# A change to a kernel

A Trainium2 kernel in Tile. Each change is traced through the code before it is run; then its result is given, and at the end why.

## The inputs

From the reference program:

~~~python
D_MODEL = 2048
BATCH = 1
SEQ = 256
DEPTH = 2
EXPAND = 2
D_INNER = EXPAND * D_MODEL
PLE_DIM = 256
N_MIXERS = 2
POOL_WINDOWS = (2, 4, 8, 16)
N_POOL_GROUPS = len(POOL_WINDOWS)
POOL_GROUP_DIM = D_INNER // N_POOL_GROUPS
LRU_HEADS = 16
LRU_BLOCK = D_INNER // LRU_HEADS
CONV_WIDTH = 4
LRU_C = 8.0
RMS_EPS = 1e-6
N_POOL_LAYERS = (DEPTH + 1) // 2
N_LRU_LAYERS = DEPTH // 2
MLA_HEADS = 8
MLA_NOPE = 128
MLA_ROPE = 64
MLA_QK = MLA_NOPE + MLA_ROPE
MLA_V = 128
MLA_Q_RANK = 512
MLA_KV_RANK = 512
MLA_WIDTH = MLA_HEADS * MLA_V
ROPE_THETA = 10000.0
Q_BLOCK = 128
SGU_GROUPS = 8
SGU_CHUNK = 128
SGU_WIDTH = 1024
SGU_GROUP_DIM = SGU_WIDTH // SGU_GROUPS
GLA_HEADS = 4
GLA_DK = 128
GLA_DV = 256
GLA_GATE_RANK = 16
GLA_TAU = 16.0
GLA_CHUNK = 128
GLA_WIDTH = GLA_HEADS * GLA_DV
N_BRANCH = 3
BRANCH_WIDTH = 1024
EPS = 1e-6
IN_COLS = sum(IN_SIZES)
IN_SPLITS = tuple(int(c) for c in np.cumsum(IN_SIZES)[:-1])
_drawn_inputs = setup_inputs
def setup_inputs(seed=0):
    out = dict(first_inputs(seed))
    for name, value in second_inputs(seed + 1).items():
        if name != "x":
            out[name + "_2"] = value
    return out
def setup_inputs(seed=0):
    import zlib
    import numpy as np
    out = dict(_drawn_inputs(seed))
    spreads = {}
    factors = {'conv_b': 3.203,
     'lru_ba': 8.0,
     'lru_bx': 8.0,
     'g_ple_in': 3.72,
     'norm_g_2': 8.0,
     'mla_cq_norm_2': 8.0,
     'mla_ckv_norm_2': 8.0,
     'mla_w_uq_2': 3.654,
     'mla_q_norm_2': 8.0,
     'mla_k_norm_2': 8.0,
     'sgu_v_norm_2': 8.0,
     'sgu_b_s_2': 8.0,
     'gla_w_a2_2': 5.455,
     'gla_b_a_2': 8.0,
     'gla_o_norm_2': 8.0}
    for name, (base, spread) in spreads.items():
        noise = np.random.default_rng([zlib.crc32(name.encode()), seed]).standard_normal(out[name].shape)
        drawn = base * np.exp(spread * noise) if base else spread * noise
        out[name] = __import__('jax').numpy.asarray(drawn.astype(out[name].dtype))
    for name, factor in factors.items():
        out[name] = (out[name] * factor).astype(out[name].dtype)
    return out
~~~

## The kernel

This version passes the check below. Parts that the changes do not touch are left out, as marked.

~~~python
import math
from collections import deque
import numpy as np
import concourse.bass as bass
import concourse.tile as tile
from concourse import mybir
F32 = mybir.dt.float32
F32R = mybir.dt.float32r
I32 = mybir.dt.int32
U8 = mybir.dt.uint8
AF = mybir.ActivationFunctionType
ALU = mybir.AluOpType
AX = mybir.AxisListType
PSUM = bass.MemoryType.PSUM
P = 128
S = 256
NT = S // P
D = 2048
KD = D // P
E = 4096
KE = E // P
CH = 512
# ... lines 23 to 57 left out
    band = np.zeros((4, P, 384), np.float32)
# ... lines 59 to 73 left out
class Gemm:
    def __init__(self, lhs, pieces, evac, width=CH, pre=None, kind="x", tag=""):
        self.lhs, self.pieces, self.evac, self.width = lhs, pieces, evac, width
        self.pre, self.kind, self.tag = pre, kind, tag
class Net:
    NBIG = 7
    RAW, SPL = 4, 3
# ... lines 81 to 88 left out
    def name(self, s):
        self.n += 1
        return f"{s}_{self.n}"
# ... lines 92 to 97 left out
    def tmp(self, shape, dtype, tag, bufs=None):
        bufs = bufs or self.BUFS.get(tag, 1)
        return self.tp.tile(shape, dtype, tag=tag, name=self.name(tag), bufs=bufs)
# ... lines 101 to 106 left out
    def act(self, out, in_, func=AF.Identity, scale=1.0, bias=0.0, accum=None):
        kw = {} if accum is None else {"accum_out": accum}
        self.nc.scalar.activation(out, in_, func, bias=bias, scale=scale, **kw)
    def stt(self, out, in0, scalar, in1, op0, op1):
        self.nc.vector.scalar_tensor_tensor(out=out, in0=in0, scalar=scalar, in1=in1, op0=op0, op1=op1)
# ... lines 112 to 124 left out
    def rsqrt(self, ss, mean, eps=EPS):
        n = ss.shape[-1]
        v, r, t = self.small([P, n]), self.small([P, n]), self.small([P, n])
        V = self.nc.vector
# ... lines 129 to 132 left out
        for _ in range(3):
            self.tt(t, r, r, ALU.mult)
            self.tt(t, t, v, ALU.mult)
            self.stt(r, t, 1.5, r, ALU.subtract, ALU.mult)
# ... lines 137 to 141 left out
    def add(self, item):
        self.plan.append(item)
    def w_pieces(self, w, nk, c0, width=CH, step=2):
        out = []
        for k0 in range(0, nk, step):
            ks = min(step, nk - k0)
            src = w[k0 * P:(k0 + ks) * P, c0:c0 + width].rearrange("(k p) n -> p k n", p=P)
            out.append((list(range(k0, k0 + ks)), [ks, width], [(None, src)]))
        return out
    def load_raw(self, j):
        kts, shape, dmas = self.wlist[j]
        t = self.wp.tile([P] + shape, F32, tag="raw", name=self.name("raw"), bufs=self.RAW)
# ... lines 154 to 157 left out
        self.raw[j] = t
    def split(self, j):
        _, shape, _ = self.wlist[j]
        r = self.raw.pop(j)
        hi = self.wp.tile([P] + shape, F32R, tag="whi", name=self.name("whi"), bufs=self.SPL)
        lo = self.wp.tile([P] + shape, F32R, tag="wlo", name=self.name("wlo"), bufs=self.SPL)
        with self.tc.high_priority(offset=self.SPLIT_PRIO):
            self.nc.scalar.copy(hi, r)
            self.tt(lo, r, hi.bitcast(F32), ALU.subtract)
        self.wsp[j] = (hi, lo)
# ... lines 168 to 178 left out
    def task(self, gen):
        self.bg.append(gen)
        return gen
    def step(self, n=1):
        for _ in range(n):
# ... lines 184 to 192 left out
    def run(self):
        self.wlist = [p for it in self.plan if isinstance(it, Gemm) for p in it.pieces]
        self.raw, self.wsp = {}, {}
# ... lines 196 to 198 left out
        for it in self.plan:
            if not isinstance(it, Gemm):
                it()
                continue
            ps = [self.psa.tile([P, CH], F32, tag="acc", name=self.name("acc")) for _ in range(2)]
            np_ = len(it.pieces)
            for i, (kts, shape, _) in enumerate(it.pieces):
                self.cur = (it.tag, i)
                self.ensure(j + self.SPL - 1)
                if it.pre:
                    it.pre(i)
                hi, lo = self.wsp.pop(j)
                j += 1
                if it.kind == "x":
                    for t in range(NT):
                        for q, kt in enumerate(kts):
                            xh, xl = it.lhs(kt)[t]
                            first = i == 0 and q == 0
                            last = i == np_ - 1 and q == len(kts) - 1
                            for x_, w_, st_, sp_ in ((xh, hi, first, False), (xh, lo, False, False),
                                                     (xl, hi, False, last)):
                                self.mm(ps[t][:, :it.width], x_, w_[:, q, :], st_, sp_)
                else:
                    it.lhs(ps, hi, lo)
                if i < np_ - 1:
                    self.step(self.rate if it.kind == "x" else 0)
            it.evac(ps)
            self.step(self.rate)
        self.drain()
    def x_to_hT(self, gcols, hi, lo, pairs):
        for j in pairs:
            ps = self.trp([P, 2, S])
            for kk in range(2):
                kt = 2 * j + kk
                for t in range(NT):
                    self.transpose(ps[:, kk, t * P:(t + 1) * P], self.x[:, t, kt * P:(kt + 1) * P])
            for kk in range(2):
                kt = 2 * j + kk
                g = gcols[:, kt:kt + 1]
                self.act(hi[:, kt, :], ps[:, kk, :], scale=g)
                self.stt(lo[:, kt, :], ps[:, kk, :], g, hi[:, kt, :].bitcast(F32), ALU.mult, ALU.subtract)
    def hT_pre(self, gcols, st):
        def pre(i):
            if i == 0:
                self.x_to_hT(gcols, st["hi"], st["lo"], [0, 1])
            elif i + 1 < KD // 2:
                self.x_to_hT(gcols, st["hi"], st["lo"], [i + 1])
        return pre
    def hT_alloc(self, st):
        st["hi"], st["hib"] = self.big(F32R, [KD, S])
        st["lo"], st["lob"] = self.big(F32R, [KD, S])
    def hT_free(self, st):
        self.release(st["hib"])
        self.release(st["lob"])
    @staticmethod
    def lhs_of(st):
        def f(kt):
            return [(st["hi"][:, kt, t * P:(t + 1) * P], st["lo"][:, kt, t * P:(t + 1) * P]) for t in range(NT)]
        return f
    def x_stats(self, st):
# ... lines 259 to 266 left out
        self.keep_rstd(st, self.rsqrt(s2, 1.0 / D))
# ... lines 268 to 273 left out
    def y_transposed(self, src, hi, lo):
        pss = []
        for j in range(2):
            ps = self.trp([P, 2, S])
            for kk in range(2):
                for t in range(NT):
                    self.transpose(ps[:, kk, t * P:(t + 1) * P], src(t)[:, (2 * j + kk) * P:(2 * j + kk + 1) * P])
            pss.append(ps)
        for j, ps in enumerate(pss):
            self.nc.scalar.copy(hi[:, 2 * j:2 * j + 2, :], ps)
            self.tt(lo[:, 2 * j:2 * j + 2, :], ps, hi[:, 2 * j:2 * j + 2, :].bitcast(F32), ALU.subtract)
    def build(self, upto=4, first=0):
        tc, nc, a = self.tc, self.nc, self.a
        from contextlib import ExitStack
        with ExitStack() as es:
# ... lines 289 to 297 left out
            self.x = self.cp.tile([P, NT, D], F32, name="x")
# ... lines 299 to 304 left out
            if first:
                self.turn("g1")
                for _ in self.more_params():
# ... lines 308 to 320 left out
        def f():
            if name == self.pname:
                return
            self.pname = name
            if self.tpool is not None:
                self.tpool.__exit__(None, None, None)
            if name == "s0":
                self.fconst.__exit__(None, None, None)
                self.fconst = None
                self.sconst = self.tc.tile_pool(name="sconst", bufs=1, reuse_waits="tile")
                self.scp = self.sconst.__enter__()
            self.tpool = self.tc.tile_pool(name=name, bufs=1, reuse_waits="tile")
            self.tp = self.tpool.__enter__()
        return f
    def prologue(self):
        nc, a = self.nc, self.a
        self.cfs = self.cp.tile([P, FCW], F32, name="cfs")
        nc.sync.dma_start(self.cfs[:, 0:P], a["c_f"][:, 0:P])
        self.pv = {}
        rr = lambda ap: ap.rearrange("(k p) -> k p", p=P)
        rows = {}
        rowt = self.tmp([P, 4, P], F32, "u8")
        def load(idx, parts):
            rows[idx] = rowt[:, len(rows), :]
            r = 0
            for key, src, n in parts:
                (nc.sync if idx == "g1" else nc.gpsimd).dma_start(rows[idx][r:r + n, :], src)
                self.pv[key] = (idx, r, n)
                r += n
        def turn(idx):
            r = max(v[1] + v[2] for v in self.pv.values() if isinstance(v, tuple) and v[0] == idx)
            ps = self.trp([P, P])
            self.transpose(ps[:, :r], rows[idx][:r, :])
            t = (self.cp if idx == "g2" else self.fcp).tile([P, P], F32, name=f"pcol{idx}")
            nc.vector.tensor_copy(t[:, :r], ps[:, :r])
            self.pv[idx] = t
        load("g1", [(f"g_pre{i}", rr(a["g_pre"][i]), KD) for i in range(2)]
             + [(f"g_ple_in{i}", rr(a["g_ple_in"][i]), KD) for i in range(2)])
        self.x_loads = deque()
# ... lines 360 to 364 left out
        load("g2", [(f"norm_g{l}", rr(a["norm_g_2"][l]), KD) for l in range(2)]
# ... lines 366 to 368 left out
        load("g3", [(f"conv{k}", rr(a["conv_w"][0, k]), KE) for k in range(4)])
        load("g4", [("conv_b", rr(a["conv_b"][0]), KE), ("ba", rr(a["lru_ba"][0]), KE),
                    ("bx", rr(a["lru_bx"][0]), KE), ("lam", rr(a["lru_L"][0]), KE)])
        self.nc.sync.dma_start(*self.x_loads.popleft())
        self.turn = turn
    def more_params(self):
        for idx in ("g2", "g3", "g4"):
            self.turn(idx)
            yield
    def pcol(self, key):
        idx, r, n = self.pv[key]
        return self.pv[idx][:, r:r + n]
    def layer_f(self, i):
        a, nc = self.a, self.nc
        st = {}
        def start():
            self.drain()
            self.phase(f"f{i}")()
            self.hT_alloc(st)
            st["y"] = []
            for q in range(4):
                st["y"].append(self.big(F32R, [16, S]))
            self.task(self.x_stats(st))
# ... lines 392 to 398 stand in the diff
        self.add(start)
        first = {"pre": self.hT_pre(self.pcol_lazy(f"g_pre{i}"), st)}
        def g_in(c, evac, tag):
            pre = first.pop("pre", None)
            self.add(Gemm(self.lhs_of(st), self.w_pieces(a["w_in"][i], KD, c * CH), evac, pre=pre, tag=tag))
        if i % 2 == 0:
            self.pool_plan(i, st, g_in)
        else:
            self.lru_plan(i, st, g_in)
        self.out_gate_plan(i, st)
    def pcol_lazy(self, key):
        class L:
            def __getitem__(s, k):
                return self.pcol(key)[k]
        return L()
    def load_p(self, i, st):
# ... lines 415 to 417 left out
        for _ in range(8):
            yield
        pT = self.tmp([P, 2, 2, S], F32R, "u8")
        st["pT"] = [pT[:, h] for h in range(2)]
        ps = self.trp([P, 2, S])
        for kt in range(2):
            for t in range(NT):
                self.transpose(ps[:, kt, t * P:(t + 1) * P], pt[:, t, kt * P:(kt + 1) * P])
        self.act(st["pT"][0], ps)
        self.tt(st["pT"][1], ps, st["pT"][0].bitcast(F32), ALU.subtract)
    def pool_plan(self, i, st, g_in):
# ... lines 429 to 431 left out
        def u_evac(c):
            def f(ps):
                u = self.tmp([P, 2, NT, CH], F32R, "u8")
                for t in range(NT):
                    self.act(u[:, 0, t, :], ps[t], scale=st["r"][t])
                    self.stt(u[:, 1, t, :], ps[t], st["r"][t], u[:, 0, t, :].bitcast(F32), ALU.mult, ALU.subtract)
                ud[c] = u
# ... lines 439 to 445 left out
        def d_task(c):
# ... lines 447 to 451 left out
            for jj in range(2):
                ps = self.trp([P, 2, S])
                for kk in range(2):
                    ct = 2 * jj + kk
                    cs = slice(ct * P, (ct + 1) * P)
                    for h in range(2):
                        self.mm(ps[:, kk, :], u[:, h, 0, cs], b[:, 0:S], h == 0, False)
                    for h in range(2):
                        self.mm(ps[:, kk, P:], u[:, h, 1, cs], b[:, S:], False, h == 1)
                k0 = half * 4 + 2 * jj
                self.nc.scalar.copy(dT[:, 0, k0:k0 + 2, :], ps)
                self.tt(dT[:, 1, k0:k0 + 2, :], ps, dT[:, 0, k0:k0 + 2, :].bitcast(F32), ALU.subtract)
                yield
        def p_evac(c):
            g = c // 2
            def f(ps):
                pb = self.tmp([P, NT, CH], F32, "pb", bufs=2)
                for t in range(NT):
                    inv = self.cf("inv")[:, t * 4 + g:t * 4 + g + 1]
                    self.stt(pb[:, t, :], ps[t], inv, st[("bb", c)], ALU.mult, ALU.add)
                    self.tt(pb[:, t, :], pb[:, t, :], st[("bs", c)], ALU.mult)
                st[("pb", c)] = pb
            return f
        def p_load(c):
            st[("bb", c)] = self.bcast(a["pool_b"][j, c * CH:(c + 1) * CH], tag="bc")
            st[("bs", c)] = self.bcast(a["pool_scale"][j, c * CH:(c + 1) * CH], tag="bc")
        def z_evac(c):
            def f(ps):
                pb = st[("pb", c)]
                for t in range(NT):
                    th = self.tmp([P, CH], F32, "s2")
                    self.act(th, ps[t], AF.Tanh, scale=st["rh"][t])
                    self.stt(th, th, 1.0, ps[t], ALU.add, ALU.mult)
                    self.stt(pb[:, t, :], th, st["rh"][t], pb[:, t, :], ALU.mult, ALU.mult)
# ... lines 486 to 492 stand in the diff
        def U(c):
            g_in(c, u_evac(c), f"U{c}")
            if c % 2 == 0:
                self.add(lambda g=c // 2: band(g))
        def D(c):
            self.add(lambda: self.task(d_task(c)))
        def PZ(c):
            g = c // 2
            def lhs(kt):
                dT = st["dT"]
                return [(dT[:, 0, kt, t * P:(t + 1) * P], dT[:, 1, kt, t * P:(t + 1) * P]) for t in range(NT)]
# ... lines 504 to 510 stand in the diff
                D(2 * g + 2)
                U(2 * g + 3)
                D(2 * g + 3)
                if g < 2:
                    U(2 * g + 4)
                else:
                    pass
        def fin():
            self.release(st["dTb"])
        self.add(fin)
    def y_dst(self, st, c):
        y = st["y"]
        k = (c % 4) * 4
        return y[c // 4][0][:, k:k + 4, :], y[2 + c // 4][0][:, k:k + 4, :]
    def out_gate_plan(self, i, st):
        a, nc = self.a, self.nc
        late = []
        def start():
            self.hT_free(st)
            st["og"], st["ogb"] = self.big(F32, [NT, D])
            st["e"], st["eb"] = self.big(F32, [NT, D])
            st["ss"] = self.small([P, NT * 4])
            self.task(self.load_p(i, st))
        self.add(start)
        for f in st.get("late", ()):
            late.append(f)
        def y_lhs(kt):
            y = st["y"]
            return [(y[kt // 16][0][:, kt % 16, t * P:(t + 1) * P],
                     y[2 + kt // 16][0][:, kt % 16, t * P:(t + 1) * P]) for t in range(NT)]
        def o_evac(c):
            def f(ps):
                cs = slice(c * CH, (c + 1) * CH)
                for t in range(NT):
                    junk = self.tmp([P, CH], F32, "s2")
                    self.act(junk, ps[t], AF.Square, accum=st["ss"][:, t * 4 + c:t * 4 + c + 1])
                    self.tt(st["og"][:, t, cs], ps[t], st[("gp", c)], ALU.mult)
            return f
        def chain(src, key):
            with self.tc.high_priority():
                chain_(src, key)
        def chain_(src, key):
            s2 = self.small([P, NT])
            nc.vector.tensor_reduce(out=s2, in_=st[key].rearrange("p (t c) -> p t c", t=NT), axis=AX.X, op=ALU.add)
            r = self.rsqrt(s2, 1.0 / D)
            for c in range(4):
                cs = slice(c * CH, (c + 1) * CH)
                for t in range(NT):
                    self.stt(self.x[:, t, cs], src[:, t, cs], r[:, t:t + 1], self.x[:, t, cs], ALU.mult, ALU.add)
        for c in range(4):
            def ld(c=c):
                st[("gp", c)] = self.bcast(a["g_post"][i, c * CH:(c + 1) * CH], tag="bc")
            self.add(ld)
            self.add(Gemm(y_lhs, self.w_pieces(a["w_out"][i], KE, c * CH), o_evac(c), tag=f"O{c}"))
        def mid():
            self.drain()
            for f in late:
                f()
            chain(st["og"], "ss")
        self.add(mid)
        def p_lhs(kt):
            return [(st["pT"][0][:, kt, t * P:(t + 1) * P], st["pT"][1][:, kt, t * P:(t + 1) * P]) for t in range(NT)]
        def e_evac(c):
            def f(ps):
                for t in range(NT):
                    self.act(st["e"][:, t, c * CH:(c + 1) * CH], ps[t], scale=0.5)
            return f
        for c in range(4):
            self.add(Gemm(p_lhs, self.w_pieces(a["w_ple"][i], 2, c * CH), e_evac(c), tag=f"E{c}"))
        sg = {}
        def gstart():
            for _, b in st["y"]:
                self.release(b)
            self.hT_alloc(sg)
            self.release(st["ogb"])
            self.task(self.x_stats(sg))
            st["ss2"] = self.small([P, NT * 4])
        self.add(gstart)
        def g_evac(c):
            def f(ps):
                cs = slice(c * CH, (c + 1) * CH)
                e = st["e"]
                for t in range(NT):
                    th = self.tmp([P, CH], F32, "s2")
                    self.act(th, ps[t], AF.Tanh, scale=sg["rh"][t])
                    self.stt(e[:, t, cs], th, 1.0, e[:, t, cs], ALU.add, ALU.mult)
                    self.act(th, e[:, t, cs], AF.Square, accum=st["ss2"][:, t * 4 + c:t * 4 + c + 1])
                    self.tt(e[:, t, cs], e[:, t, cs], st[("go", c)], ALU.mult, eng=nc.gpsimd if c < 3 else None)
            return f
        for c in range(4):
            def ld(c=c):
                st[("go", c)] = self.bcast(a["g_ple_out"][i, c * CH:(c + 1) * CH], tag="bc")
            self.add(ld)
            pre = self.hT_pre(self.pcol_lazy(f"g_ple_in{i}"), sg) if c == 0 else None
            self.add(Gemm(self.lhs_of(sg), self.w_pieces(a["w_ple_gate"][i], KD, c * CH), g_evac(c), pre=pre,
                          tag=f"G{c}"))
        def end():
            self.drain()
            chain(st["e"], "ss2")
            self.hT_free(sg)
            self.release(st["eb"])
        self.add(end)
    def finish(self, gen):
        while gen in self.bg:
            self.step()
    def exp_neg(self, v, n):
        S_ = lambda: self.small([P, n])
        k, r, p = S_(), S_(), S_()
        ki = self.tmp([P, n], I32, "smi", bufs=2)
        self.ts(v, v, 87.0, None, ALU.min, None)
        self.ts(ki, v, 1.4426950408889634, None, ALU.mult, None)
        self.nc.vector.tensor_copy(k, ki)
        self.stt(r, k, -0.693359375, v, ALU.mult, ALU.add)
        self.stt(r, k, 2.12194440e-4, r, ALU.mult, ALU.add)
# ... lines 625 to 632 left out
    def log1p01(self, e, n):
        d, s, s2, p = [self.small([P, n]) for _ in range(4)]
# ... lines 635 to 644 left out
    def lru_prep(self, st):
        lp = self.tmp([P, 4, KE], F32, "lrup")
# ... lines 647 to 649 left out
        v, m = self.small([P, KE]), self.small([P, KE])
        self.stt(v, lam, -1.0, lam, ALU.mult, ALU.max)
        e = self.exp_neg(v, KE)
        yield
        p = self.log1p01(e, KE)
# ... lines 655 to 660 left out
    def lru_plan(self, i, st, g_in):
# ... lines 662 to 664 left out
        def u_evac(c):
            def f(ps):
                u = self.tmp([P, NT, CH], F32, "tok4")
                for t in range(NT):
                    self.act(u[:, t, :], ps[t], scale=st["r"][t])
                us[c] = u
            return f
        def conv_task(c):
# ... lines 673 to 678 left out
            for jj in range(2):
                ps = self.trp([P, 2, S])
                for kk in range(2):
                    for t in range(NT):
                        self.transpose(ps[:, kk, t * P:(t + 1) * P], u[:, t, (2 * jj + kk) * P:(2 * jj + kk + 1) * P])
# ... lines 684 to 687 left out
            uhl = self.tmp([P, 2, 4, S], F32R, "u8")
            uhs[c] = uhl
            hi, lo = uhl[:, 0], uhl[:, 1]
            for f in range(4):
                k = c * 4 + f
                w = [self.pcol(f"conv{q}")[:, k:k + 1] for q in range(4)]
                self.act(uc[:, f, :], ut[:, f, 3:3 + S], scale=w[3], bias=self.pcol("conv_b")[:, k:k + 1])
                for q in (2, 1, 0):
                    self.stt(uc[:, f, :], ut[:, f, q:q + S], w[q], uc[:, f, :], ALU.mult, ALU.add)
                if f % 2 == 1:
                    yield
            self.nc.scalar.copy(hi, uc)
            self.tt(lo, uc, hi.bitcast(F32), ALU.subtract)
        def l_mm(c, k):
            def f(ps, whi, wlo):
                for mat in range(2):
                    for jt in range(2):
                        o = ps[mat][:, jt * S:(jt + 1) * S]
                        for it in range(2):
                            uh, ul = uhs[c][:, 0, 2 * k + it, :], uhs[c][:, 1, 2 * k + it, :]
                            js = slice(jt * P, (jt + 1) * P)
                            self.mm(o, whi[:, mat * 2 + it, js], uh, it == 0, False)
                            self.mm(o, whi[:, mat * 2 + it, js], ul, False, False)
                            self.mm(o, wlo[:, mat * 2 + it, js], uh, False, it == 1)
            return f
        def l_evac(c, k):
            def f(ps):
                if k == 0:
                    tl[c] = (st["lg"][:, 0], st["lg"][:, 1])
                for mat in range(2):
                    for jt in range(2):
                        q = 2 * k + jt
                        b = st["lp"][:, mat, c * 4 + q:c * 4 + q + 1]
                        self.act(tl[c][mat][:, q, :], ps[mat][:, jt * S:(jt + 1) * S], AF.Tanh, scale=0.5, bias=b)
                if k == 1:
                    self.task(gate_task(c))
            return f
        def gate_task(c):
# ... lines 726 to 730 left out
            for q in range(4):
                k = c * 4 + q
                s4 = st["lp"][:, 3, k:k + 1]
                self.act(r0[:, q, :], t[:, q, :], AF.Exp, scale=s4, bias=s4)
            for q in range(4):
                k = c * 4 + q
                s2 = st["lp"][:, 2, k:k + 1]
                self.act(t[:, q, :], t[:, q, :], AF.Tanh, scale=s2, bias=s2)
# ... lines 739 to 741 left out
            self.stt(m, t, 1.0, r0, ALU.add, ALU.mult)
            self.stt(m, m, 2.0, r0, ALU.subtract, ALU.mult)
            self.ts(r0, m, -2.0, -1.0, ALU.mult, ALU.add, eng=nc.gpsimd)
            self.stt(ti, ti, 1.0, uc, ALU.add, ALU.mult)
# ... lines 746 to 751 left out
            for q in range(4):
                nc.vector.tensor_tensor_scan(out=h[:, q, :], data0=r0[:, q, :], data1=ti[:, q, :], initial=0.0,
                                             op0=ALU.mult, op1=ALU.subtract)
            hs[c] = h
        def z_evac(c):
            def f(ps):
                if c + 1 < 8:
                    self.finish(convs[c + 1])
                z = self.tmp([P, NT, CH], F32, "tok4")
                for t in range(NT):
                    self.act(z[:, t, :], ps[t], scale=st["r"][t])
                if c < 7:
                    self.task(y_task(c, z))
                else:
                    zlast.append(z)
            return f
        def y_task(c, z):
            yield
            h = hs.pop(c)
            hi, lo = self.y_dst(st, c)
            pss = []
            for jj in range(2):
                ps = self.trp([P, 2, S])
                for kk in range(2):
                    for t in range(NT):
                        self.transpose(ps[:, kk, t * P:(t + 1) * P], z[:, t, (2 * jj + kk) * P:(2 * jj + kk + 1) * P])
                pss.append(ps)
            yield
            for jj in range(2):
                ps = pss[jj]
                th = self.tmp([P, 2, S], F32, "s2")
                self.act(th, ps, AF.Tanh, scale=0.5)
                self.stt(th, th, 1.0, ps, ALU.add, ALU.mult)
                self.stt(th, th, 0.5, h[:, 2 * jj:2 * jj + 2, :], ALU.mult, ALU.mult)
                self.nc.scalar.copy(hi[:, 2 * jj:2 * jj + 2, :], th)
                self.tt(lo[:, 2 * jj:2 * jj + 2, :], th, hi[:, 2 * jj:2 * jj + 2, :].bitcast(F32), ALU.subtract)
        convs, zlast = {}, []
        def T(c):
            def f():
                convs[c] = self.task(conv_task(c))
            self.add(f)
        def U(c):
            g_in(c, u_evac(c), f"U{c}")
        def L(c):
            self.add(lambda: self.finish(convs[c]))
            for k in range(2):
# ... lines 798 to 800 left out
                self.add(Gemm(l_mm(c, k), [([0], [4, S], dmas)], l_evac(c, k), kind="lru", tag=f"L{hd}"))
        U(0); T(0); U(1)
        for c in range(8):
# ... lines 804 to 807 left out
            if c + 2 < 8:
                U(c + 2)
        L(7)
        self.add(lambda: self.task(y_task(7, zlast[0])))
# ... lines 812 to 814 left out
    def rope_tables(self):
# ... lines 816 to 837 left out
        self.stt(r, k, -c1, ang, ALU.mult, ALU.add)
        self.stt(r, k, -c2, r, ALU.mult, ALU.add)
        self.stt(r, k, -c3, r, ALU.mult, ALU.add)
# ... lines 841 to 859 left out
    def layer_s(self, l):
# ... lines 861 to 864 left out
        V, G = nc.vector, nc.gpsimd
        def start():
# ... lines 867 to 873 left out
            wa2 = st["D"][0:17, 2048:2560]
# ... lines 875 to 879 left out
            self.task(self.x_stats(st))
            if l == 0:
# ... lines 882 to 885 left out
                self.task(self.rope_tables())
        self.add(start)
        first = {"pre": self.hT_pre(self.pcol_lazy(f"norm_g{l}"), st)}
        def proj(c0, evac, tag, width=CH):
            pieces = self.w_pieces(w_in, KD, c0, width)
            self.add(Gemm(self.lhs_of(st), pieces, evac, width=width, pre=first.pop("pre", None), tag=tag))
        def proj_segments(c0, widths, segs):
            for n, w in enumerate(widths):
                c1 = c0 + w
                parts = [(max(c0, b), min(c1, e), b, f) for b, e, f in segs if max(c0, b) < min(c1, e)]
                def evac(ps, parts=parts, c0=c0, c1=c1):
                    for b, e, sb, f in parts:
                        for t in range(NT):
                            f(ps[t][:, b - c0:e - c0], t, b - sb, e - b)
                    for b, e, f in segs:
                        if c0 < e <= c1 and hasattr(f, "done"):
                            f.done()
                proj(c0, evac, f"p{c0}", width=w)
                c0 = c1
        def evac_scaled(dst, scale=None):
            def f(ps):
                for t in range(NT):
                    self.act(dst(t), ps[t], scale=(scale or st["r"])[t])
            return f
        def seg_copy(dst):
            def f(ps, t, o, w):
                self.act(dst(t)[:, o:o + w], ps, scale=st["r"][t])
# ... lines 913 to 915 left out
        def silu2(ps, t):
            th = self.tmp([P, CH], F32, "s2")
            self.act(th, ps[t], AF.Tanh, scale=st["rh"][t])
            self.stt(th, th, 1.0, ps[t], ALU.add, ALU.mult)
            return th
        def qc_evac(ps):
            rq = self.small([P, NT])
            for t in range(NT):
                self.ts(rq[:, t:t + 1], st["r"][t], 128 ** -0.5, None, ALU.mult, None)
                self.act(vw("A", 0, 512)[:, t, :], ps[t], scale=rq[:, t:t + 1])
# ... lines 926 to 930 left out
        self.add(lambda: self.task(self.gla_task(l, st, vw)))
        class CSeg:
            def __init__(cs, n):
                cs.n, cs.parts = n, 0
            def __call__(cs, ps, t, o, w):
# ... lines 936 to 938 left out
                self.act(vw("D", 1024 * cs.n, 512)[:, t, o:o + w], ps, scale=st["r"][t])
                junk = self.tmp([P, CH], F32, "s2")
                self.act(junk[:, :w], ps, AF.Square, scale=st["r"][t], accum=cs.ss[:, t * 2 + k:t * 2 + k + 1])
# ... lines 942 to 949 left out
        def c_task(n):
            key = ("cq_g", "ckv_g")[n] + str(l)
            yield
            for j in range(2):
                ps = self.trp([P, 2, S])
                for kk in range(2):
                    for t in range(NT):
                        k = 2 * j + kk
                        self.transpose(ps[:, kk, t * P:(t + 1) * P], vw("D", 1024 * n, 512)[:, t, k * P:(k + 1) * P])
                for kk in range(2):
                    k = 2 * j + kk
                    g = self.pcol(key)[:, k:k + 1]
                    hi, lo = st["cT"][:, n, 0, k, :], st["cT"][:, n, 1, k, :]
                    self.act(hi, ps[:, kk, :], scale=g)
                    self.stt(lo, ps[:, kk, :], g, hi.bitcast(F32), ALU.mult, ALU.subtract)
# ... lines 965 to 970 left out
        def zc_evac(c):
            def f(ps):
                for t in range(NT):
                    zz = silu2(ps, t)
                    self.stt(vw("C", 2048, 1024)[:, t, c * CH:(c + 1) * CH].rearrange("p (h n) -> p h n", n=256),
                             zz.rearrange("p (h n) -> p h n", n=256), st["rh"][t],
                             st["go"].unsqueeze(1).to_broadcast([P, 2, 256]), ALU.mult, ALU.mult)
# ... lines 978 to 986 left out
        def ub_evac(c):
            def f(ps):
                for t in range(NT):
                    self.act(st["gu"][:, t, c * CH:(c + 1) * CH], ps[t], AF.Gelu_apprx_tanh, scale=st["r"][t])
            return f
        def vb_evac(c):
            def f(ps):
                for t in range(NT):
                    d = st["gv"][:, t, c * CH:(c + 1) * CH]
                    self.act(d, ps[t], AF.Gelu_apprx_tanh, scale=st["r"][t])
                for t in range(NT):
                    d = st["gv"][:, t, c * CH:(c + 1) * CH]
                    junk = self.tmp([P, CH], F32, "s2")
                    self.act(junk, d, AF.Square, accum=st["ssv"][:, t * 2 + c:t * 2 + c + 1])
                if c == 1:
                    s2 = self.small([P, NT])
                    V.tensor_reduce(out=s2, in_=st["ssv"].rearrange("p (t c) -> p t c", t=NT), axis=AX.X, op=ALU.add)
                    r = self.rsqrt(s2, 1.0 / 1024)
                    for cc in range(2):
                        g = st["gvn"][:, cc * CH:(cc + 1) * CH]
                        for t in range(NT):
                            d = st["gv"][:, t, cc * CH:(cc + 1) * CH]
                            self.stt(d, d, r[:, t:t + 1], g, ALU.mult, ALU.mult)
            return f
        def zb_evac(c):
            def f(ps):
                for t in range(NT):
                    zz = silu2(ps, t)
                    d = st["gu"][:, t, c * CH:(c + 1) * CH]
                    self.stt(d, zz, st["rh"][t], d, ALU.mult, ALU.mult)
# ... lines 1017 to 1021 left out
        def up_start():
            self.drain()
            self.task(self.yc_task(st, vw))
# ... lines 1025 to 1027 left out
            self.task(self.ws_task(st))
            st["q"], st["qb"] = self.big(F32, [4096])
        self.add(up_start)
        def c_lhs(n):
            def f(kt):
                return [(st["cT"][:, n, 0, kt, t * P:(t + 1) * P], st["cT"][:, n, 1, kt, t * P:(t + 1) * P])
                        for t in range(NT)]
            return f
        for c in range(3):
            self.add(Gemm(c_lhs(0), self.w_pieces(a["mla_w_uq_2"][l], 4, c * CH),
# ... lines 1038 to 1043 left out
        for c in range(4):
            self.add(Gemm(c_lhs(1), self.w_pieces(a["mla_w_ukv_2"][l], 4, c * CH),
                          lambda ps, c=c: evac_scaled(lambda t: vw("kv", 0, 2048)[:, t, c * CH:(c + 1) * CH],
                                                      st["rc1"])(ps), tag=f"ukv{c}"))
        def mla_start():
            self.release(st["cTb"])
            st["Q"], st["Qb"] = self.big(F32, [4096])
            st["prep"] = self.task(self.mla_prep(l, st, vw))
# ... lines 1052 to 1054 left out
        def za_evac(c):
            def f(ps):
                for t in range(NT):
                    zz = silu2(ps, t)
                    self.ts(vw("K", 2048, 1024)[:, t, c * CH:(c + 1) * CH], zz, st["rh"][t], None, ALU.mult, None,
                            eng=G)
                if c == 1:
                    st["att"] = self.task(self.att_task(st, vw))
                    st["sgu"] = self.task(self.sgu_task(l, st))
# ... lines 1064 to 1066 left out
        def gate_evac(b, c):
            def f(ps):
                th = self.tmp([P, NT, CH], F32, "p4")
                for t in range(NT):
                    self.act(th[:, t, :], ps[t], AF.Tanh, scale=st["rh"][t])
                st[("th", b)] = th
            return f
        def br_evac(b, c, first_, last_):
            def f(ps):
                th = st.pop(("th", b))
                for t in range(NT):
                    self.stt(th[:, t, :], th[:, t, :], 1.0, ps[t], ALU.add, ALU.mult)
                if first_:
                    st["mc"] = th
                else:
                    self.tt(st["mc"], st["mc"], th, ALU.add, eng=None if last_ else G)
                if last_:
                    self.task(m_task(c, st["mc"]))
            return f
        def m_task(c, mc):
            if c == 0:
                st["mh"], st["mhb"] = self.big(F32R, [KD, S])
                st["ml"], st["mlb"] = self.big(F32R, [KD, S])
            yield
            self.y_transposed(lambda t: mc[:, t, :], st["mh"][:, 4 * c:4 * c + 4, :], st["ml"][:, 4 * c:4 * c + 4, :])
        def br_lhs(b):
            def f(kt):
                y = st[f"yT{b}"]
                return [(y[:, 0, kt, t * P:(t + 1) * P], y[:, 1, kt, t * P:(t + 1) * P]) for t in range(NT)]
            return f
        order = (2, 0, 1)
        for c in range(4):
            for n, b in enumerate(order):
                proj(COL["gate"] + b * D + c * CH, gate_evac(b, c), f"g{b}{c}")
                if c == 0 and b != 2:
                    self.add(lambda b=b: self.finish(st[("att", "sgu")[b]]))
                self.add(Gemm(br_lhs(b), self.w_pieces(a["w_branch_2"][l, b], 8, c * CH),
# ... lines 1104 to 1109 left out
        def m_lhs(kt):
            return [(st["mh"][:, kt, t * P:(t + 1) * P], st["ml"][:, kt, t * P:(t + 1) * P]) for t in range(NT)]
        def x_evac(c):
            def f(ps):
                cs = slice(c * CH, (c + 1) * CH)
                for t in range(NT):
                    self.stt(self.x[:, t, cs], ps[t], 0.5, self.x[:, t, cs], ALU.mult, ALU.add)
                    if l == 1:
                        nc.sync.dma_start(self.out[0, t * P:(t + 1) * P, cs], self.x[:, t, cs])
            return f
        for c in range(4):
            self.add(Gemm(m_lhs, self.w_pieces(a["w_out_2"][l], KD, c * CH), x_evac(c), tag=f"o{c}"))
# ... lines 1122 to 1125 left out
    def gla_task(self, l, st, vw):
        nc = self.nc
        V, G = nc.vector, nc.gpsimd
        A, B, D_ = st["A"], st["B"], st["D"]
# ... lines 1130 to 1136 left out
        at = self.tmp([P, NT, H, P], F32, "p4")
        G.memset(at, 0.0)
        arT = D_[0:17, 2560:2560 + S]
        G.memset(arT, 1.0)
        ps = self.trp()
# ... lines 1142 to 1157 left out
        for c in range(NT):
            e = self.tmp([P, CH], F32, "s2")
            self.stt(e, la[:, c, :], -1.0, la[:, c, :], ALU.mult, ALU.min)
            self.act(e, e, AF.Exp)
            es.append(e)
        for c in range(NT):
            self.act(es[c], es[c], AF.Ln, bias=1.0)
            self.stt(la[:, c, :], la[:, c, :], 0.0, es[c], ALU.min, ALU.subtract)
# ... lines 1166 to 1188 left out
        for n in range(8):
            for c in range(NT):
                X = self.tmp([P, 768], F32, "p3") if n < 7 else None
                if n < 7:
# ... lines 1193 to 1197 left out
                    self.tt(two(x0)[:, :, 1, :], bv[:, :, 1, :], beta, ALU.subtract)
                    self.tt(two(x0)[:, :, 0, :], beta, bv[:, :, 0, :], ALU.subtract)
                    self.act(x0, x0, AF.Exp)
                    self.tt(x1, two(qT[:, c, :])[:, :, 1, :], two(x0)[:, :, 1, :], ALU.mult)
                    self.tt(x0, kT[:, c, :], x0, ALU.mult, eng=G)
# ... lines 1203 to 1211 left out
        KD_, Y, KT = [self.tmp([P, 768], F32, "p3")[:, 0:CH] for _ in range(3)]
        for h in range(H):
            hs = slice(h * P, (h + 1) * P)
            last = bT[:, 0, (h + 1) * P - 1:(h + 1) * P]
            self.act(KD_[:, hs], bT[:, 0, hs], AF.Exp, scale=-1.0, bias=last)
# ... lines 1217 to 1261 left out
    def yc_task(self, st, vw):
        o, z = vw("C", 0, 1024), vw("C", 2048, 1024)
        st["yT2"], st["yT2b"] = self.big(F32R, [2, 8, S])
        for cc in range(2):
            for t in range(NT):
                for h in range(2 * cc, 2 * cc + 2):
                    hs = slice(h * S, (h + 1) * S)
                    self.stt(o[:, t, hs], o[:, t, hs], st["ro"][:, t * 4 + h:t * 4 + h + 1], z[:, t, hs],
# ... lines 1270 to 1274 left out
    def mla_prep(self, l, st, vw):
        nc = self.nc
        V, G = nc.vector, nc.gpsimd
# ... lines 1278 to 1310 left out
        def rope(dst, src, n, W):
# ... lines 1312 to 1320 left out
            self.tt(dst[:, :, 0:32], w[0], w[1], ALU.subtract)
            self.tt(dst[:, :, 32:64], w[2], w[3], ALU.add)
        for t in range(NT):
            qh = q[:, t, :].rearrange("p (h n) -> p h n", h=H)
            self.tt(qh, qh, st["gq"].unsqueeze(1).to_broadcast([P, H, QK]), ALU.mult, eng=G)
# ... lines 1326 to 1348 left out
        for t in range(NT):
# ... lines 1350 to 1352 left out
            self.tt(kn, kn, st["gk"][:, 0:P].unsqueeze(1).to_broadcast([P, H, P]), ALU.mult, eng=G)
# ... lines 1354 to 1365 left out
    def att_task(self, st, vw):
        nc = self.nc
        V = nc.vector
# ... lines 1369 to 1372 left out
        tmp = [self.tmp([P, 768], F32, "p3") for _ in range(4)]
# ... lines 1374 to 1381 left out
        def softmax(h, ps):
            sm = tmp[h % 4][:, 0:384]
            self.tt(sm, ps[:, 0:384], self.cf("causal"), ALU.add)
            mx, nb, se, ri = [self.small([P, NT]) for _ in range(4)]
# ... lines 1386 to 1388 left out
            for i, (o, w) in enumerate(((0, P), (P, S))):
                self.act(sm[:, o:o + w], sm[:, o:o + w], AF.Exp, scale=st["cs"][:, 0, h, i:i + 1], bias=nb[:, i:i + 1],
# ... lines 1391 to 1400 left out
        def values(h, pT, ri):
# ... lines 1402 to 1406 left out
            for t in range(NT):
                self.stt(ya(t, h), ps[:, t * P:(t + 1) * P], ri[:, t:t + 1],
# ... lines 1409 to 1422 left out
        for cc in range(2):
            yield
            pss = []
            for j in range(2):
                ps = self.trp([P, 2, S])
                for kk in range(2):
                    for t in range(NT):
                        self.transpose(ps[:, kk, t * P:(t + 1) * P], ya(t, 4 * cc + 2 * j + kk))
                pss.append(ps)
            for j, ps in enumerate(pss):
                k = 4 * cc + 2 * j
                hi, lo = st["yT0"][:, 0, k:k + 2, :], st["yT0"][:, 1, k:k + 2, :]
                nc.scalar.copy(hi, ps)
                self.tt(lo, ps, hi.bitcast(F32), ALU.subtract)
# ... lines 1437 to 1448 left out
    def sgu_task(self, l, st):
# ... lines 1450 to 1452 left out
        for j in range(2):
            for t in range(NT):
# ... lines 1455 to 1458 left out
                for k in range(4):
                    g = 4 * j + k
                    gs = slice(g * P, (g + 1) * P)
                    self.stt(gu[:, t, gs], ps[:, k * P:(k + 1) * P], bs[:, g:g + 1], gu[:, t, gs], ALU.add, ALU.mult)
# ... lines 1463 to 1467 left out
_INS = ["x", "p", "w_in", "w_out", "g_pre", "g_post", "pool_w", "pool_b", "pool_scale", "conv_w", "conv_b",
        "lru_wa", "lru_ba", "lru_wx", "lru_bx", "lru_L", "w_ple", "w_ple_gate", "g_ple_in", "g_ple_out",
# ... lines 1470 to 1472 left out
def kernel(**inputs):
# ... lines 1474 to 1482 left out
    out = nc.dram_tensor("out_0_dram", (1, S, D), F32, kind="ExternalOutput").ap()
# ... lines 1484 to 1487 left out
~~~

## The check

Each version is built for the chip and then run in the instruction-level simulator with its race detector on. The run must end, and the outputs must be finite and agree with the reference within bounds. A version can fail by a data race, a semaphore race, a deadlock, NaN or inf, wrong values, a read of memory that it has not written, or a refusal by the build. The simulator fills memory that was never written with NaN and refuses most reads of bytes that still belong to an earlier tile. Tile gives a tile its slot at its first write; tiles of one tag take their slots in the order in which the code first writes them, while other ready work may be reordered; a deadlock over slots is found when the kernel is built.

## Change 1, to the kernel above

~~~diff
--- before.py
+++ after.py
@@ -392,7 +392,6 @@
             self.BUFS["bc"] = 2 - i % 2
             if i == 0:
                 self.turn("g1")
-                self.task(self.more_params())
             else:
                 self.task(self.lru_prep(st))
             self.rate = 2
@@ -486,7 +485,8 @@
                 self.task(y_task(c))
             return f
         def y_task(c):
-            yield
+            for _ in range(4):
+                yield
             pb = st.pop(("pb", c))
             hi, lo = self.y_dst(st, c)
             self.y_transposed(lambda t: pb[:, t, :], hi, lo)
@@ -504,7 +504,9 @@
             self.add(lambda: p_load(c))
             self.add(Gemm(lhs, self.w_pieces(a["pool_w"][j, g], 8, (c % 2) * CH), p_evac(c), tag=f"P{c}"))
             g_in(8 + c, z_evac(c), f"Z{c}")
-        U(0); D(0); U(1); D(1); U(2)
+        U(0); D(0); U(1); D(1)
+        self.add(lambda: self.task(self.more_params()))
+        U(2)
         for g in range(4):
             PZ(2 * g); PZ(2 * g + 1)
             if g < 3:
~~~

### Trace

1. Hunks in the diff's order.
   - Hunk 1: `self.task(self.more_params())` leaves layer 0's `start`. This moves the reads of `rowt` (tag "u8") for g2, g3 and g4, and the `pcol` writes.
   - Hunk 2: `y_task(c)` yields four times instead of once before it reads `pb` (tag "pb", bufs=2) and writes `y`.
   - Hunk 3: the `more_params` task is now added after `D(1)` and before `U(2)`.

2. Hunk 2, slots. Can `pb` of c+2 be written in code before `y_task(c)` has read `pb` of c? `y_task(0)` starts in Z0's evac. The run loop then does `self.step(self.rate)` with rate 2. P1 has 8/2 = 4 pieces, so `if i < np_ - 1` gives three times 2 steps, then 2 more, and Z1 has 8 pieces. The body is the fifth resume, while `pb` of 2 comes only in P2's evac. For `pb` of 7 against `pb` of 5, P6, Z6 and P7 lie between. Even with a few tasks sharing the steps there is room.

3. Hunk 2, end of layer. Does O0 read `y` of c=7 before its writes are traced? Those columns are kt 28 to 31. O0 has 16 pieces of two, and kt 28 is piece 14. After Z7's evac there are 2 steps, then two per O0 piece, so about 30 steps lie before the read. `load_p` and `x_stats`-style tasks take about ten resumes, and five belong to `y_task(7)`. The order of service inside `step` is left out, but the count leaves room under FIFO or turn-taking. The hunk does not look harmful.

4. Hunks 1 and 3, consumers. Who needs the columns? g2 holds `norm_g` keys for the later layers; g3 and g4 hold the conv and LRU vectors of layer 1. Layer 1's `start` calls `self.drain()` before `self.task(self.lru_prep(st))`, so a task added in layer 0 is complete in code by then. g1 is still turned in `start`. Names and data are in place.

5. Hunks 1 and 3, the source tile. `rowt = self.tmp([P, 4, P], F32, "u8")` holds all four row groups, and the loads write it first, so it takes the first "u8" slot. Its last readers are the transposes of `rows[idx]` in `turn("g4")`. The same tag serves `u = self.tmp([P, 2, NT, CH], F32R, "u8")`, which is 2·2·512·4 = 8192 bytes per slot. `start` finds `self.phase("f0")` either already open or opens it; `rowt` must come from an open `tp`, so the pool is shared if the prologue ran under f0. That call is left out.

6. First trips. Before the change, `more_params` ran in U0's 14 in-loop steps, so `rowt` was dead before u0 or u1 was written. After it, the code order is `rowt`, u0 (U0's evac), u1 (U1's evac), and only then, during U2, the turns of g2, g3 and g4. How many slots has "u8"? `BUFS` is left out. The plan `U(0); D(0); U(1); D(1); U(2)` consumes u0 during U1 and u1 during U2, so two slots serve it. A third costs 8 KiB beside 7·16 = 112 KiB of big tiles (if each is [KD, S], as allocated), 40 KiB of raw/whi/wlo, 16 KiB of x and more. Two or fewer is the likely count, though not printed.

7. With two slots: u0 takes the second, and u1's first write, `self.act(u[:, 0, t, :], ...)`, needs either that slot back from `d_task(0)`, or `rowt`'s release, hence g4's transpose. Can the scheduler hoist that transpose? Its output is `ps = self.trp([P, P])`, and the transpose tiles share a rotating PSUM supply whose tiles of one tag are first written in code order. `d_task(1)` is appended to `bg` before `more_params`. With service in order, or by turns, its `ps = self.trp([P, 2, S])` precedes g4's. Its matmul reads `u[:, h, 0, cs]` of u1.

8. The cycle, if u1 can only get `rowt`'s slot: u1 waits for `rowt`'s release; that waits for g4's transpose; that waits for its place behind `d_task(1)`'s `trp` tile; that tile's first matmul waits for u1. With one slot the same holds a step earlier at u0 and `d_task(0)`. With three slots u0 and u1 fit, and u2 at the end of U2 comes after 14 steps, enough for the three turns; no cycle then.

9. Other places. The added lambda is not a `Gemm`, so `run` calls it with `it()`. The three transposes and `tensor_copy` are unchanged and legal: PSUM is read by VectorE, which the Trainium skill's PSUM page allows. No space is added.

10. Weighing: the `y_task` delay closes by counting. The moved `more_params` keeps `rowt` alive across first writes of later tiles of its own tag, with its reader traced behind work that needs those tiles. The forecast is a slot deadlock found at the build; the reservation is the unprinted count for "u8" and the service order in `step`.

Verdict before the run: it deadlocks (chance of passing: 17 in 100).

### Result

The version deadlocked.

~~~text
DeadlockException: Deadlock detected!
Tile bc_179_1007 (needed by I-1008, InstDMACopy from kernel.py::140) is waiting for a slot of tag 'bc' of pool 'f0' (bufs=2); all of that tag's slots are held by bc_134_770, bc_135_772.
Tile braw_440_2470 (needed by I-2471, InstDMACopy from kernel.py::441) is waiting for a slot of tag 'braw' of pool 'f0' (bufs=1); all of that tag's slots are held by braw_286_1618.
Tile band_287_1620 (needed by I-1621, InstTensorCopy from kernel.py::443) is waiting for a slot of tag 'band' of pool 'f0' (bufs=2); all of that tag's slots are held by band_133_768, band_69_405.
Tile u8_67_398 (needed by I-399, InstActivation from kernel.py::109) is waiting for a slot of tag 'u8' of pool 'f0' (bufs=1); all of that tag's slots are held by u8_1_87.
Tile whi_81_468 (needed by I-470, InstTensorCopy from kernel.py::165) is waiting for a slot of tag 'whi' of pool 'w' (bufs=3); all of that tag's slots are held by whi_64_380, whi_72_409, whi_78_450.
Tile raw_83_472 (needed by I-473, InstDMACopy from kernel.py::155) is waiting for a slot of tag 'raw' of pool 'w' (bufs=4); all of that tag's slots are held by raw_62_357, raw_66_384, raw_74_413, raw_80_454.
If the tiles on a line above must be live at the same time, raise bufs= for their tag or give some of them another tag.
  line 1486, in kernel: with tile.TileContext(nc) as tc:
~~~

## Trying a fix

Step 8 found it, in its one-slot form: `u8_67_398` is u0, "u8" has bufs=1, and `rowt` (`u8_1_87`) holds the slot. The late `more_params` must keep its place, so `rowt` needs a slot outside "u8"; "pb" is unused until P0's evacuation and has room.

~~~diff
--- before.py
+++ after.py
@@ -340,5 +340,5 @@
         rr = lambda ap: ap.rearrange("(k p) -> k p", p=P)
         rows = {}
-        rowt = self.tmp([P, 4, P], F32, "u8")
+        rowt = self.tmp([P, 4, P], F32, "pb", bufs=2)
         def load(idx, parts):
             rows[idx] = rowt[:, len(rows), :]
~~~

u0 gets the "u8" slot at once. `rowt` takes 2 KiB of a 4 KiB "pb" slot, so no space is added. The three turns fall within U2's 14 in-loop steps, before P0 writes its `pb`; only P1's can need that slot. Remaining risks are an unprinted early user of "pb", the left-out `step`, or a fault in the longer `y_task` delay. Chance of passing: 88 in 100.

The patched version passed the check.

The pass confirms that `rowt` outside "u8" breaks the cycle; it was not run on a chip. The patch cures the fault for the check and keeps the whole change. It gives up a spare "pb" slot while `rowt` lives. "Unused until P0's evacuation" and the turns' place in U2 guess at left-out lines. "Only P1's can need that slot" is too narrow: `p_evac` makes one `pb` per `c`, so later ones can need it too.

## Why change 1 failed

The rule, from the check's text: a tile gets its slot at its first write, and tiles of one tag are first written in code order. A tile therefore must not wait for a slot whose last readers themselves wait, here through that same order on another tag, for work that reads the waiting tile. The `trp` link in that queue is likely; the message does not show it.

Before the change, `start` queued `more_params`, and its turns likely fell in U0's 14 in-loop steps, ahead of u0.

On a chip. The build stops while the instructions are being ordered, so no program exists and nothing reaches a chip.

The trace in hindsight. Steps 5 to 8 decided it. Steps 5 and 6 hold, and so does the one-slot outcome in step 8. The recounts hold too: 8 pieces give 7 × 2 = 14 steps, a "u8" slot is 8192 bytes, kt 28 falls in piece 14.

Step 6 estimated the "u8" count from left-out `BUFS` as two or fewer; the message settles it at 1, so the branch that step 8 gave in one sentence is the one that occurred. Steps 7 and 8 also rested on the unprinted service order in `step`, which neither the message nor the pass shows.

Steps 2 and 3 named no second fault; the `y_task` delay stays in the patched version, which passed.

To carry over. When a task that reads a tile is moved later in the code, list the tiles of the same tag first written before its new place. Compare them with the tag's slots, and check whether the moved readers wait, for a PSUM tile or for anything else, on work that consumes those later tiles.
